# Expert-routing gathers: marking unused and duplicate row slots out of range so the indirect DMA skips them

A Trainium2 kernel in Tile, reviewed for correctness before it was run.

## The reference

~~~python
import math
import jax, jax.numpy as jnp
from jax import lax
import numpy as np
D_MODEL = 1024
BATCH = 1
SEQ = 512
DEPTH = 1
ROPE_THETA = 500000.0
POS_OFFSET_MAX = 4096
MLA_HEADS = 8
MLA_NOPE = 64
MLA_ROPE = 32
MLA_V = 64
Q_LORA = 256
KV_LORA = 128
ATTN_QBLOCK = 128
MOBA_HEADS = 8
MOBA_HD = 64
MOBA_ROT = MOBA_HD // 4
MOBA_BLOCK = 256
MOBA_TOPK = 3
MOBA_QCHUNK = 128
MIX_WIDTH = MLA_HEADS * MLA_V + MOBA_HEADS * MOBA_HD
IN_COLS = Q_LORA + KV_LORA + MLA_ROPE + 3 * MOBA_HEADS * MOBA_HD
N_EXPERTS = 32
MOE_TOPK = 4
D_FF = 1024
SWIGLU_LIMIT = 7.0
SWIGLU_ALPHA = 1.702
MOE_BLOCK = 128
DN_ALPHA = (2.0 * DEPTH) ** 0.25
DN_BETA = (8.0 * DEPTH) ** -0.25
kernel_name = 'hymba_mla_moba_gptoss_deepnorm'
def _rms_norm(x, g, eps=1e-6):
    xf = x.astype(jnp.float32)
    y = xf * lax.rsqrt(jnp.mean(xf * xf, axis=-1, keepdims=True) + eps)
    return (y * g.astype(jnp.float32)).astype(x.dtype)
def _layer_norm(x, g, b, eps=1e-5):
    xf = x.astype(jnp.float32)
    mu = jnp.mean(xf, axis=-1, keepdims=True)
    var = jnp.mean(jnp.square(xf - mu), axis=-1, keepdims=True)
    y = (xf - mu) * lax.rsqrt(var + eps)
    return (y * g.astype(jnp.float32) + b.astype(jnp.float32)).astype(x.dtype)
def _rope_tables(positions, d_rot):
    inv_freq = ROPE_THETA ** (-jnp.arange(0, d_rot, 2, dtype=jnp.float32) / d_rot)
    ang = positions.astype(jnp.float32)[..., None] * inv_freq
    return jnp.cos(ang), jnp.sin(ang)
def _apply_rope(x, cos, sin):
    half = x.shape[-1] // 2
    x1, x2 = x[..., :half], x[..., half:]
    c = cos.astype(x.dtype)
    s = sin.astype(x.dtype)
    return jnp.concatenate([x1 * c - x2 * s, x2 * c + x1 * s], axis=-1)
def _mla(q_lat, kv_lat, k_rope_raw, cos, sin, q_a_norm, w_q_b, kv_a_norm, w_kv_b):
    B, T = q_lat.shape[:2]
    q = (_rms_norm(q_lat, q_a_norm) @ w_q_b).reshape(B, T, MLA_HEADS, MLA_NOPE + MLA_ROPE)
    q_nope = q[..., :MLA_NOPE]
    q_rope = _apply_rope(q[..., MLA_NOPE:], cos[:, :, None, :], sin[:, :, None, :])
    kv = (_rms_norm(kv_lat, kv_a_norm) @ w_kv_b).reshape(B, T, MLA_HEADS, MLA_NOPE + MLA_V)
    k_nope = kv[..., :MLA_NOPE].transpose(0, 2, 1, 3)
    v = kv[..., MLA_NOPE:].transpose(0, 2, 1, 3)
    k_rope = _apply_rope(k_rope_raw, cos, sin)
    nqb = T // ATTN_QBLOCK
    qn_b = q_nope.reshape(B, nqb, ATTN_QBLOCK, MLA_HEADS, MLA_NOPE).transpose(1, 0, 3, 2, 4)
    qr_b = q_rope.reshape(B, nqb, ATTN_QBLOCK, MLA_HEADS, MLA_ROPE).transpose(1, 0, 3, 2, 4)
    scale = 1.0 / math.sqrt(MLA_NOPE + MLA_ROPE)
    kpos = jnp.arange(T)
    def q_block(args):
        i, qn_i, qr_i = args
        s = (jnp.einsum('bhqd,bhkd->bhqk', qn_i, k_nope)
             + jnp.einsum('bhqd,bkd->bhqk', qr_i, k_rope)).astype(jnp.float32) * scale
        qpos = i * ATTN_QBLOCK + jnp.arange(ATTN_QBLOCK)
        s = jnp.where(kpos[None, :] <= qpos[:, None], s, -jnp.inf)
        p = jax.nn.softmax(s, axis=-1).astype(v.dtype)
        return jnp.einsum('bhqk,bhkd->bhqd', p, v)
    out = lax.map(q_block, (jnp.arange(nqb), qn_b, qr_b))
    return out.transpose(1, 0, 3, 2, 4).reshape(B, T, MLA_HEADS * MLA_V)
def _moba(q, k, v, cos, sin):
    B, T = q.shape[:2]
    H, d = MOBA_HEADS, MOBA_HD
    q = q.reshape(B, T, H, d)
    k = k.reshape(B, T, H, d)
    v = v.reshape(B, T, H, d)
    c4, s4 = cos[:, :, None, :], sin[:, :, None, :]
    q = jnp.concatenate([_apply_rope(q[..., :MOBA_ROT], c4, s4), q[..., MOBA_ROT:]], axis=-1)
    k = jnp.concatenate([_apply_rope(k[..., :MOBA_ROT], c4, s4), k[..., MOBA_ROT:]], axis=-1)
    q, k, v = (t.transpose(0, 2, 1, 3) for t in (q, k, v))
    nb = -(-T // MOBA_BLOCK)
    lp = nb * MOBA_BLOCK
    pad = ((0, 0), (0, 0), (0, lp - T), (0, 0))
    kblk = jnp.pad(k, pad).reshape(B, H, nb, MOBA_BLOCK, d)
    vblk = jnp.pad(v, pad).reshape(B, H, nb, MOBA_BLOCK, d)
    kmean = jnp.mean(kblk.astype(jnp.float32), axis=3)
    gate = jnp.einsum('bhtd,bhnd->bhtn', q.astype(jnp.float32), kmean)
    cur = jnp.arange(T) // MOBA_BLOCK
    gate = jnp.where(jnp.arange(nb)[None, :] < cur[:, None], gate, -jnp.inf)
    k_sel = min(MOBA_TOPK, nb)
    _, sel = lax.top_k(gate, k_sel)
    nqc = T // MOBA_QCHUNK
    q_items = q.reshape(B, H, nqc, MOBA_QCHUNK, d).transpose(0, 2, 1, 3, 4).reshape(B * nqc, H, MOBA_QCHUNK, d)
    sel_items = sel.reshape(B, H, nqc, MOBA_QCHUNK, k_sel).transpose(0, 2, 1, 3, 4).reshape(B * nqc, H, MOBA_QCHUNK, k_sel)
    scale = 1.0 / math.sqrt(d)
    hidx = jnp.arange(H)[:, None, None]
    def chunk(args):
        j, qc, selc = args
        b = j // nqc
        c = j % nqc
        kb = kblk[b]
        vb = vblk[b]
        ks = kb[hidx, selc]
        vs = vb[hidx, selc]
        qpos = c * MOBA_QCHUNK + jnp.arange(MOBA_QCHUNK)
        valid = jnp.arange(k_sel)[None, :] < (qpos // MOBA_BLOCK)[:, None]
        s_sel = jnp.einsum('hqd,hqkpd->hqkp', qc, ks).astype(jnp.float32) * scale
        s_sel = jnp.where(valid[None, :, :, None], s_sel, -jnp.inf).reshape(H, MOBA_QCHUNK, k_sel * MOBA_BLOCK)
        own = (c * MOBA_QCHUNK) // MOBA_BLOCK
        kown = lax.dynamic_index_in_dim(kb, own, axis=1, keepdims=False)
        vown = lax.dynamic_index_in_dim(vb, own, axis=1, keepdims=False)
        kpos = own * MOBA_BLOCK + jnp.arange(MOBA_BLOCK)
        s_own = jnp.einsum('hqd,hpd->hqp', qc, kown).astype(jnp.float32) * scale
        s_own = jnp.where(kpos[None, :] <= qpos[:, None], s_own, -jnp.inf)
        p = jax.nn.softmax(jnp.concatenate([s_sel, s_own], axis=-1), axis=-1).astype(vs.dtype)
        p_sel = p[..., :k_sel * MOBA_BLOCK].reshape(H, MOBA_QCHUNK, k_sel, MOBA_BLOCK)
        p_own = p[..., k_sel * MOBA_BLOCK:]
        return (jnp.einsum('hqkp,hqkpd->hqd', p_sel, vs)
                + jnp.einsum('hqp,hpd->hqd', p_own, vown))
    out = lax.map(chunk, (jnp.arange(B * nqc), q_items, sel_items))
    return out.reshape(B, nqc, H, MOBA_QCHUNK, d).transpose(0, 1, 3, 2, 4).reshape(B, T, H * d)
def _moe(x, w_router, b_router, w_gate, b_gate, w_up, b_up, w_down, b_down):
    B, T, D = x.shape
    n_tok = B * T
    xf = x.reshape(n_tok, D)
    logits = (xf @ w_router + b_router).astype(jnp.float32)
    top_vals, top_idx = lax.top_k(logits, MOE_TOPK)
    gates = jax.nn.softmax(top_vals, axis=-1)
    n_asg = n_tok * MOE_TOPK
    e_flat = top_idx.reshape(n_asg).astype(jnp.int32)
    order = jnp.argsort(e_flat, stable=True)
    sorted_e = e_flat[order]
    counts = jnp.bincount(e_flat, length=N_EXPERTS).astype(jnp.int32)
    padded = (counts + MOE_BLOCK - 1) // MOE_BLOCK * MOE_BLOCK
    pad_end = jnp.cumsum(padded).astype(jnp.int32)
    pad_start = pad_end - padded
    grp_start = (jnp.cumsum(counts) - counts).astype(jnp.int32)
    rank = jnp.arange(n_asg, dtype=jnp.int32) - grp_start[sorted_e]
    dest_sorted = (pad_start[sorted_e] + rank).astype(jnp.int32)
    dest = jnp.zeros((n_asg,), jnp.int32).at[order].set(dest_sorted)
    n_rows = n_asg + N_EXPERTS * MOE_BLOCK
    n_blk = n_rows // MOE_BLOCK
    row_tok = jnp.full((n_rows,), n_tok, jnp.int32).at[dest_sorted].set((order // MOE_TOPK).astype(jnp.int32))
    blk_start = jnp.arange(n_blk, dtype=jnp.int32) * MOE_BLOCK
    blk_expert = jnp.clip(jnp.searchsorted(pad_end, blk_start, side='right'), 0, N_EXPERTS - 1)
    x_pad = jnp.concatenate([xf, jnp.zeros((1, D), xf.dtype)], axis=0)
    def expert_block(args):
        e, rows = args
        xb = x_pad[rows]
        g = jnp.minimum(xb @ w_gate[e] + b_gate[e], SWIGLU_LIMIT)
        u = jnp.clip(xb @ w_up[e] + b_up[e], -SWIGLU_LIMIT, SWIGLU_LIMIT)
        h = g * jax.nn.sigmoid(SWIGLU_ALPHA * g) * (u + 1.0)
        return h @ w_down[e] + b_down[e]
    y_rows = lax.map(expert_block, (blk_expert, row_tok.reshape(n_blk, MOE_BLOCK))).reshape(n_rows, D)
    y = jnp.einsum('nk,nkd->nd', gates.astype(x.dtype), y_rows[dest.reshape(n_tok, MOE_TOPK)])
    return y.reshape(B, T, D)
def setup_inputs(seed: int = 0) -> dict:
    key = jax.random.key(seed)
    ks = jax.random.split(key, 32)
    L, D = DEPTH, D_MODEL
    nrm = jax.random.normal
    sD = D ** -0.5
    x = nrm(ks[0], (BATCH, SEQ, D), jnp.float32)
    offs = jax.random.randint(ks[1], (BATCH, 1), 0, POS_OFFSET_MAX, dtype=jnp.int32)
    positions = (offs + jnp.arange(SEQ, dtype=jnp.int32)[None, :]).astype(jnp.int32)
    mh = MOBA_HEADS * MOBA_HD
    w_in = jnp.concatenate([
        nrm(ks[2], (L, D, Q_LORA)) * sD,
        nrm(ks[3], (L, D, KV_LORA)) * sD,
        nrm(ks[4], (L, D, MLA_ROPE)) * sD,
        nrm(ks[5], (L, D, mh)) * sD,
        nrm(ks[6], (L, D, mh)) * sD,
        nrm(ks[7], (L, D, mh)) * sD * DN_BETA,
    ], axis=-1)
    q_a_norm = 1.0 + 0.01 * nrm(ks[8], (L, Q_LORA))
    w_q_b = nrm(ks[9], (L, Q_LORA, MLA_HEADS * (MLA_NOPE + MLA_ROPE))) * Q_LORA ** -0.5
    kv_a_norm = 1.0 + 0.01 * nrm(ks[10], (L, KV_LORA))
    wk_b = nrm(ks[11], (L, KV_LORA, MLA_HEADS, MLA_NOPE)) * KV_LORA ** -0.5
    wv_b = nrm(ks[12], (L, KV_LORA, MLA_HEADS, MLA_V)) * KV_LORA ** -0.5 * DN_BETA
    w_kv_b = jnp.concatenate([wk_b, wv_b], axis=-1).reshape(L, KV_LORA, MLA_HEADS * (MLA_NOPE + MLA_V))
    w_o = nrm(ks[13], (L, MIX_WIDTH, D)) * MIX_WIDTH ** -0.5 * DN_BETA
    ln1_g = 1.0 + 0.01 * nrm(ks[14], (L, D))
    ln1_b = 0.01 * nrm(ks[15], (L, D))
    w_router = nrm(ks[16], (L, D, N_EXPERTS)) * sD
    b_router = 0.01 * nrm(ks[17], (L, N_EXPERTS))
    w_gate = nrm(ks[18], (L, N_EXPERTS, D, D_FF)) * sD
    b_gate = 0.01 * nrm(ks[19], (L, N_EXPERTS, D_FF))
    w_up = nrm(ks[20], (L, N_EXPERTS, D, D_FF)) * sD
    b_up = 0.01 * nrm(ks[21], (L, N_EXPERTS, D_FF))
    w_down = nrm(ks[22], (L, N_EXPERTS, D_FF, D)) * D_FF ** -0.5 * DN_BETA
    b_down = 0.01 * nrm(ks[23], (L, N_EXPERTS, D))
    ln2_g = 1.0 + 0.01 * nrm(ks[24], (L, D))
    ln2_b = 0.01 * nrm(ks[25], (L, D))
    return {'x': x, 'positions': positions, 'w_in': w_in, 'q_a_norm': q_a_norm, 'w_q_b': w_q_b,
            'kv_a_norm': kv_a_norm, 'w_kv_b': w_kv_b, 'w_o': w_o, 'ln1_g': ln1_g, 'ln1_b': ln1_b,
            'w_router': w_router, 'b_router': b_router, 'w_gate': w_gate, 'b_gate': b_gate,
            'w_up': w_up, 'b_up': b_up, 'w_down': w_down, 'b_down': b_down,
            'ln2_g': ln2_g, 'ln2_b': ln2_b}
def reference(x, positions, w_in, q_a_norm, w_q_b, kv_a_norm, w_kv_b, w_o, ln1_g, ln1_b,
              w_router, b_router, w_gate, b_gate, w_up, b_up, w_down, b_down, ln2_g, ln2_b):
    cos_a, sin_a = _rope_tables(positions, MLA_ROPE)
    cos_b, sin_b = _rope_tables(positions, MOBA_ROT)
    o1 = Q_LORA
    o2 = o1 + KV_LORA
    o3 = o2 + MLA_ROPE
    mh = MOBA_HEADS * MOBA_HD
    h = x
    for l in range(DEPTH):
        proj = h @ w_in[l]
        a = _mla(proj[..., :o1], proj[..., o1:o2], proj[..., o2:o3], cos_a, sin_a,
                 q_a_norm[l], w_q_b[l], kv_a_norm[l], w_kv_b[l])
        m = _moba(proj[..., o3:o3 + mh], proj[..., o3 + mh:o3 + 2 * mh], proj[..., o3 + 2 * mh:],
                  cos_b, sin_b)
        mix = jnp.concatenate([a, m], axis=-1) @ w_o[l]
        h = _layer_norm(DN_ALPHA * h + mix, ln1_g[l], ln1_b[l])
        ffn = _moe(h, w_router[l], b_router[l], w_gate[l], b_gate[l], w_up[l], b_up[l], w_down[l], b_down[l])
        h = _layer_norm(DN_ALPHA * h + ffn, ln2_g[l], ln2_b[l])
    return h
_drawn_inputs = setup_inputs
def setup_inputs(seed=0):
    import zlib
    import numpy as np
    out = dict(_drawn_inputs(seed))
    spreads = {}
    factors = {'q_a_norm': 8.0,
     'kv_a_norm': 8.0,
     'ln1_g': 9.886,
     'ln1_b': 8.532,
     'b_router': 12.41,
     'b_gate': 28.864,
     'b_up': 30.264,
     'b_down': 38.344,
     'ln2_g': 185.303,
     'ln2_b': 182.339}
    for name, (base, spread) in spreads.items():
        noise = np.random.default_rng([zlib.crc32(name.encode()), seed]).standard_normal(out[name].shape)
        drawn = base * np.exp(spread * noise) if base else spread * noise
        out[name] = __import__('jax').numpy.asarray(drawn.astype(out[name].dtype))
    for name, factor in factors.items():
        out[name] = (out[name] * factor).astype(out[name].dtype)
    return out
~~~

## The kernel before

This version passed the check below.

Parts that the change does not touch are left out, as marked.

~~~python
import math
from contextlib import ExitStack
import numpy as np
import concourse.bass as bass
import concourse.tile as tile
from concourse import mybir
from concourse._compat import with_exitstack
F32 = mybir.dt.float32
F32R = mybir.dt.float32r
BF16 = mybir.dt.bfloat16
I32 = mybir.dt.int32
AF = mybir.ActivationFunctionType
ALU = mybir.AluOpType
AX = mybir.AxisListType
PSUM = bass.MemoryType.PSUM
DRAM = bass.MemoryType.DRAM
P = 128
T = 512
NT = T // P
D = 1024
KD = D // P
E = 32
FF = 1024
DN_ALPHA = 2.0 ** 0.25
NLARGE = 16
NFIX = 2
NEG = -1.0e30
NBMAX = 64
NWARM = 32
RANK_OF_STEP = [0, 1]
# ... lines 31 to 33 left out
LARGE = [r < NLARGE for r in RANK_OF_STEP]
NXTRA = 9
XTRA0, XTRA1 = 10, 181
_C = {}
def _const_array():
    cols = []
    def put(name, a):
        a = np.asarray(a, np.float32)
        off = sum(c.shape[1] for c in cols)
        _C[name] = (off, a.shape[1])
        cols.append(a)
    p = np.arange(P)
    put("ident", np.eye(P))
    put("iota", np.tile(np.arange(T)[None, :], (P, 1)))
    ia = (500000.0 ** (-np.arange(0, 32, 2) / 32.0)).astype(np.float32)
    ib = (500000.0 ** (-np.arange(0, 16, 2) / 16.0)).astype(np.float32)
    put("invrow", np.tile(np.concatenate([ia, ib])[None, :], (P, 1)))
    put("invT", (np.where(p % 32 < 16, -1.0, 1.0) * ia[p % 16])[:, None])
    tb = np.zeros((P, 2 * NT), np.float32)
    tb[:, :NT] = p[:, None]
    tb[:, NT:] = (np.arange(NT) * P)[None, :]
    put("tokid", tb)
    key = (E - 1 - np.arange(E)).astype(np.float32)
    for i in range(NFIX):
        key[i] += 200000.0 + 50000.0 * (NFIX - i)
    put("keyrow", np.tile(key[None, :], (P, 1)))
    put("keycol", key[p % E][:, None])
    put("eid", (p % E)[:, None])
    seq = np.asarray(RANK_OF_STEP, np.float32)
    sb = np.full((P, 2 * E), -1.0, np.float32)
    sb[96:128, 0:E] = seq
    sb[0:32, E:] = seq
    sb[64:96, E:] = seq
    put("seqblk", sb)
    put("seqrow", np.tile(seq[None, :], (P, 1)))
    put("iodup", np.tile(np.concatenate([np.arange(64)] * 2 + [np.arange(64, 96)] * 4)[None, :], (P, 1)))
    pad = np.stack([T + p % 64, T + 64 + p % 32], 1)
    put("padrow", pad)
    put("padidx", np.stack([2 * pad[:, 0] + p // 64, 4 * pad[:, 1] + p // 32], 1))
    put("rowmul", np.tile(np.array([[2.0, 4.0]]), (P, 1)))
    put("j64", np.tile((64.0 * np.arange(8))[None, :], (P, 1)))
    return np.ascontiguousarray(np.concatenate(cols, 1))
CONST = _const_array()
def _const_bf16():
    import ml_dtypes
    p = np.arange(P)
    a = np.concatenate([np.eye(P), np.where(p[None, :] <= p[:, None], 0.0, NEG), p[:, None] < p[None, :],
                        np.ones((P, P))], 1)
    return np.ascontiguousarray(a.astype(ml_dtypes.bfloat16))
CONSTB = _const_bf16()
@with_exitstack
def kernel_body(ctx: ExitStack, tc: tile.TileContext, a: dict, out: bass.AP, dbg=None):
    nc = tc.nc
    dbg = dbg or {}
    V, S, G, PE = nc.vector, nc.scalar, nc.gpsimd, nc.tensor
    cp = ctx.enter_context(tc.tile_pool(name="cp", bufs=1))
    ring = ctx.enter_context(tc.tile_pool(name="ring", bufs=8))
    dr = ctx.enter_context(tc.tile_pool(name="dr", bufs=1, space=DRAM))
    def rtile(name, dt=F32):
        return ring.tile([P, 4096], dt, tag="ring", name=name)
    NW = CONST.shape[1]
    x1d = dr.tile([T, D], F32, name="x1d")
    accd = dr.tile([T + 96, D], F32, name="accd")
    accd2, accd4 = accd.rearrange("t (h d) -> (t h) d", h=2), accd.rearrange("t (h d) -> (t h) d", h=4)
    hq, hk = rtile("hq"), rtile("hk")
    hxh, hxl = rtile("hxh", F32R), rtile("hxl", F32R)
    hwk, hpt, hwv, hat = (rtile(n) for n in ("hwk", "hpt", "hwv", "hat"))
    def k8(ap):
        return ap.rearrange("p (k t) -> p k t", k=KD)
    xh, xl, xT, wQ, wK, wV, attnT, qmT, kmT = (k8(t_) for t_ in (hxh, hxl, hq, hat, hwk, hwv, hat, hq, hk))
    wA = hpt[:, 0:3328].rearrange("p (k c) -> p k c", k=KD)
# ... lines 105 to 110 left out
    cst = cp.tile([P, NW], F32, name="cst")
# ... lines 112 to 114 left out
    post = cp.tile([P, NT], I32, name="post")
    gT = cp.tile([P, 3], F32, name="gT")
    cstb = cp.tile([P, 4, P], BF16, name="cstb")
    identb, cmaskb, ustrb, onesb = (cstb[:, i, :] for i in range(4))
    epst = cp.tile([P, 3], F32, name="epst")
    dumm = epst[:, 2:3]
    tokc = cp.tile([P, NT - 1, 3], BF16, name="tokc")
# ... lines 122 to 142 left out
    pp = ctx.enter_context(tc.tile_pool(name="pp", bufs=8, space=PSUM))
    def bank(name):
        return pp.tile([P, 512], F32, tag="b", name=name)
    wsrc = cp.tile([P, P], BF16, name="wsrc")
# ... lines 147 to 150 left out
    pE = tc.alloc_tile_pool(name="pE", bufs=1, side="right")
    qkT = pE.tile([P, 8, T], F32, name="qkT")
    vmo = pE.tile([P, NT, 512], F32, name="vmo")
    pB = tc.alloc_tile_pool(name="pB", bufs=1)
    def wsplit(src, n, name):
        h = pB.tile([P, 512], F32R, tag="wh", name="h" + name, bufs=3)
        l = pB.tile([P, 512], F32R, tag="wl", name="l" + name, bufs=3)
# ... lines 158 to 160 left out
    def proj_k(ps, k, h, l, n, ts_=range(NT)):
        for t in ts_:
            o = ps[t][:, 0:n]
            tt = slice(t * P, (t + 1) * P)
            PE.matmul(o, xh[:, k, tt], h[:, 0:n], start=(k == 0), stop=False)
            PE.matmul(o, xh[:, k, tt], l[:, 0:n], start=False, stop=False)
            PE.matmul(o, xl[:, k, tt], h[:, 0:n], start=False, stop=(k == KD - 1))
    INV2PI = 1.0 / (2.0 * math.pi)
    MAGIC = 12582912.0
# ... lines 170 to 184 left out
    cs = pB.tile([P, 2, NT, 24], F32, name="cs")
    posf = pB.tile([P, NT], F32, name="posf")
    ang = pB.tile([P, NT, 24], F32, name="ang")
    nb0 = pB.tile([P, NT, 24], F32, name="nb0")
# ... lines 189 to 199 left out
    cosT = pB.tile([P, T], F32, name="cosT")
    pjA = [bank(f"pjA{t}") for t in range(NT)]
    tq = trig()
    for k in range(KD):
        if k == 0:
            h, l = wsplit(wA[:, k, :], 416, f"A{k}")
        for ts_ in (slice(0, 256), slice(256, 512)) if k == 0 else (slice(0, 512),):
            S.copy(xh[:, k, ts_], xT[:, k, ts_])
            V.tensor_tensor(xl[:, k, ts_], xT[:, k, ts_], xh[:, k, ts_].bitcast(F32), ALU.subtract)
# ... lines 209 to 211 left out
        if k >= 3:
            next(tq, None)
    prep_done = [False]
    class Proj:
        def __init__(self):
# ... lines 217 to 254 left out
        def evac(self, ci, t, ps):
# ... lines 256 to 258 left out
            tok = pB.tile([P, 512], F32, tag="tok", name=f"tok{ci}_{t}", bufs=4)
            S.activation(tok, ps, AF.Copy, scale=0.125 if ci == 0 else 1.0)
            tv = tok.rearrange("p (h d) -> p h d", h=8)
            u = pB.tile([P, 8, 2, 8], F32, tag="ropu", name=f"ru{ci}_{t}")
            w_ = pB.tile([P, 8, 2, 8], F32, tag="ropw", name=f"rw{ci}_{t}")
# ... lines 264 to 279 left out
    lat = pB.tile([P, NT, 416], F32, tag="lat", name="lat")
    latH = pB.tile([P, 3, T], F32R, name="latH")
    junk = pB.tile([P, 256], BF16, name="junk")
    ss = pB.tile([P, 2, NT], F32, name="ss")
    kro = pB.tile([P, NT, 4, 32], F32, name="kro")
    krt = pB.tile([P, 4, NT, 16], F32, name="krt")
    SC_A = 1.0 / math.sqrt(96.0)
# ... lines 287 to 325 left out
    def vsplit(src, tag, name):
        v = pB.tile([P, 2, 512], F32R, tag=tag, name=name)
        vs = v if len(src.shape) == 2 else v.rearrange("p s (k c) -> p s k c", k=2)
        S.copy(vs[:, 0], src)
        V.tensor_tensor(vs[:, 1], src, vs[:, 0].bitcast(F32), ALU.subtract)
        return vs
    def mm3(ps, hi, lo, h, l, first, last):
        PE.matmul(ps, hi, h, start=first, stop=False)
        PE.matmul(ps, hi, l, start=False, stop=False)
        PE.matmul(ps, lo, h, start=False, stop=last)
    pts = []
    for t in range(NT):
# ... lines 338 to 344 left out
    latL = pB.tile([P, 3, T], F32R, tag="lat", name="latL")
# ... lines 346 to 367 left out
    for h in range(8):
# ... lines 369 to 374 left out
        if h % 2 == 0:
            j = h // 2 + 1
            vq = vsplit(wqb[:, :, 256 * j:256 * j + 256] if j < 4 else wkvb[:, 512:1024], ("pb", "vw")[j % 2], f"vq{j}")
        S.copy(qmT[0:64, h, :], ps[0:64])
        qrt = hpt[:, 512 * (h % 4):512 * (h % 4) + 512]
# ... lines 380 to 394 left out
    class Unit:
# ... lines 396 to 402 left out
        def scores(self):
# ... lines 404 to 407 left out
            for s in range(2):
                lo = 64 * s
                if mla:
                    PE.matmul(sc[s][:, :n], qmT[0:96, 2 * pr + s, qs], kmT[0:96, 2 * pr + s, :n],
                              start=True, stop=False)
                else:
                    PE.matmul(sc[s][:, :n], qkT[lo:lo + 64, pr - 4, qs], qkT[lo:lo + 64, pr, :n],
                              start=True, stop=False)
            for s in range(2):
                PE.matmul(sc[s][:, i * P:n], identb, cmaskb, start=False, stop=True)
            nmrs = pool.tile([P, 4], F32, tag="nm", name="nm" + tg, bufs=3)
            self.nm, self.rs = nmrs[:, 0:2], nmrs[:, 2:4]
            self.pb = pb0 if self.un % 2 else pool.tile([P, 2, T], F32, tag="pb", name="pb" + tg)
# ... lines 421 to 430 left out
        def trans(self):
            n, i = self.n, self.i
            self.PT = PTb[self.un % 2]
            for s in range(2):
# ... lines 435 to 437 left out
                if s == 0:
                    V.tensor_copy(self.PT[:, s, 0:n], pt[:, 0:n])
                else:
                    S.copy(self.PT[:, s, 0:n], pt[:, 0:n])
        def av(self):
            pr, i = self.pr, self.i
            pv = bank("av" + self.tg)
            v, hh = (vml, pr) if pr < 4 else (vmo, pr - 4)
            for j in range(i + 1):
                for s in range(2):
# ... lines 448 to 452 left out
    def run_units(units, fill):
        for u in units:
            p1, p2_ = pipe
            u.scores()
            if p1 is not None:
                p1.trans()
            fill(u, 0)
            if p2_ is not None:
                p2_.av()
            u.norm()
# ... lines 463 to 466 left out
    NSK = 3
# ... lines 468 to 477 left out
    def mix(t, k):
# ... lines 479 to 481 left out
        for h in range(2):
            hs = slice(512 * h, 512 * h + 512)
            if k < NSK and t in (1, 2):
                aH, aL = (a_[:, k, (t - 1) * P:t * P] for a_ in atHL)
                mm3(ps[h], aH, aL, woHL[0][:, k, hs], woHL[1][:, k, hs], k == 0, False)
                continue
            PE.matmul(ps[h], attnT[:, k, t * P:(t + 1) * P], wo[k // 4][:, k % 4, hs], start=(k == 0),
# ... lines 489 to 492 left out
    def bfill(u, w):
        if u.pr >= 4 or u.i == 3:
# ... lines 495 to 498 left out
            if u.pr >= 4 and w and u.pr < 7:
                mix(0, u.pr - 4)
        else:
            pj.adv(1)
    run_units([Unit(pr, i, pB) for pr, i in seqB], bfill)
    pB.release()
    accp = ctx.enter_context(tc.tile_pool(name="accp", bufs=1))
    xtra = ctx.enter_context(tc.tile_pool(name="xtra", bufs=1))
    def xtile(name):
        return xtra.tile([P, 4096], F32, tag="x", name=name)
    acc = xtile("acc").rearrange("p (t d) -> p t d", t=NT)
    RT = accp.tile([P, NT, 5, E], BF16, name="RT")
    PG = accp.tile([P, NT, 2 * E], F32, name="PG")
    TTr = accp.tile([P, T], F32R, name="TT")
    TT = TTr.bitcast(F32)
    psel = accp.tile([96, E], BF16, name="psel")
    ordi = accp.tile([1, E], I32, name="ordi")
    nbi = accp.tile([1, 1], I32, name="nbi")
    cnt = accp.tile([P, E + 1], F32, name="cnt")
    rank = accp.tile([P, 1], F32, name="rank")
    capc = accp.tile([P, 1], F32, name="capc")
    nbc = accp.tile([P, 1], F32, name="nbc")
    b3 = accp.tile([96, 2, FF], BF16, name="b3")
    br = accp.tile([P, E], F32, name="br")
    tsn = accp.tile([P, NT, 2], F32, name="tsn")
    xgA = accp.tile([P, KD, 96], F32, name="xgA")
    v0 = accp.tile([P, 6], F32, name="v0")
    sel0 = accp.tile([96, 1], BF16, name="sel0")
    maskd = accp.tile([P, NT, 4, E], BF16, name="maskd")
    pg = accp.tile([P, NT, 4, E], F32, name="pg")
    p2 = tc.alloc_tile_pool(name="p2", bufs=1)
    lng = p2.tile([P, 2, D], F32, name="lng")
    wr = p2.tile([P, KD, E], F32, name="wr")
# ... lines 532 to 541 left out
    def mat64(ps, xt, w, sel, brow, rot=0, ks=range(KD), st=True):
        for k in ks:
            for c in range(2):
                hf = c ^ rot
                PE.matmul(ps[64 * c:64 * c + 64, :], xt[:, k, 0:64], w[k // 4][:, k % 4, hf * 512:(hf + 1) * 512],
                          start=(st and k == 0), stop=(k == KD - 1 and brow is None))
        if brow is not None and ks[-1] == KD - 1:
            for c in range(2):
                PE.matmul(ps[64 * c:64 * c + 64, :], sel.to_broadcast([96, 64]), brow[:, c * 512:(c + 1) * 512],
                          start=False, stop=True)
    def mat32(o, xt, w, sel, brow, ks=range(KD)):
        for k in ks:
            for c in range(4):
                PE.matmul(o[32 * c:32 * c + 32, :], xt[:, k, 64:96], w[k // 4][:, k % 4, c * 256:(c + 1) * 256],
                          start=(k == 0), stop=False)
        if ks[-1] == KD - 1:
            for c in range(4):
                PE.matmul(o[32 * c:32 * c + 32, :], sel.to_broadcast([96, 32]), brow[:, c * 256:(c + 1) * 256],
                          start=False, stop=True)
    def load_acc(t):
        nc.sync.dma_start(acc[:, t, :], a["x"][t * P:(t + 1) * P, :])
# ... lines 563 to 567 left out
    lnb = p2.tile([P, KD], F32, name="lnb")
# ... lines 569 to 577 left out
    def wload(src, e, name, nchunk=1, halves=(0, 1)):
# ... lines 579 to 586 left out
        return ts
    e0 = bass.ds(0, 1)
    early = [wload(a["w_gate"], e0, "wg0")]
    def load_u0():
# ... lines 591 to 609 left out
    oh0 = p2.tile([P, NT - 1, 64], BF16, name="oh0")
    ohx = p2.tile([P, 32], F32, name="ohx")
    sel32 = p2.tile([P, E], F32, name="sel32")
    m0 = p2.tile([P, 1], BF16, name="m0")
# ... lines 614 to 623 left out
    def gen_ln(t):
        z = acc[:, t, :]
        st = p2.tile([P, 2, 6], F32, tag="lnst", name=f"lnst{t}", bufs=2)
        mv = p2.tile([P, 2], F32, tag="lnmv", name=f"lnmv{t}", bufs=2)
        nb = p2.tile([P, 1], F32, tag="lnnb", name=f"lnnb{t}", bufs=2)
# ... lines 629 to 645 left out
        x1 = x1s[t] = p2.tile([P, D], F32, tag="x1", name=f"x1_{t}")
# ... lines 647 to 665 left out
        lg = p2.tile([P, E], F32, tag="lg", name=f"lg{t}")
# ... lines 667 to 669 left out
        mx = p2.tile([P, 8], F32, tag="mx8", name=f"mx8{t}")
        mi = p2.tile([P, 8], mybir.dt.uint32, tag="mi8", name=f"mi8{t}")
        tv = p2.tile([P, 4], F32, tag="tv", name=f"tv{t}")
        ts, nv0 = tsn[:, t, 0:1], tsn[:, t, 1:2]
        mif = p2.tile([P, 4], F32, tag="mif", name=f"mif{t}")
        eq = p2.tile([P, 4, E], F32, tag="eq", name=f"eq{t}")
# ... lines 676 to 695 left out
        for t2 in range(t):
            PE.matmul(ppx, onesb, maskd[:, t2, 0, :], start=False, stop=(t2 == t - 1))
        V.scalar_tensor_tensor(pg[:, t, 3, :], ppx, 1.0, maskd[:, t, 0, :], ALU.add, ALU.mult)
        if t < NT - 1:
# ... lines 700 to 704 left out
        if t < NT - 1:
            V.tensor_scalar(va, pos0, 64.0, 32.0, ALU.is_ge, ALU.mult)
            V.tensor_tensor(pos0, pos0, va, ALU.add)
        else:
            V.tensor_scalar(va, p0, 33.0, v0[:, 1:2], ALU.is_ge, ALU.mult)
            V.tensor_scalar(vb, p0, 0.5, 64.0, ALU.is_ge, ALU.mult)
# ... lines 711 to 720 left out
    wdv = a["w_down"][e0].rearrange("o (p k) f -> p (o k f)", p=P)
    e1 = bass.ds(1, 1)
    w64 = bank
    def ln(t, n=1):
# ... lines 725 to 731 left out
    FILL = {
# ... lines 733 to 750 left out
    def gather_early():
# ... lines 752 to 756 left out
        i0 = p2.tile([64, 1], F32, name="i0")
        ii0 = p2.tile([64, 1], I32, name="ii0")
        V.tensor_reduce(i0, px0[0:64, 0:2], AX.X, ALU.add)
        V.tensor_copy(ii0, i0)
        xg = p2.tile([P, 2, T], F32, tag="pb", name="xg0").rearrange("p a b -> p (a b)")
        G.indirect_dma_start(out=xg[0:64], out_offset=None, in_=x1d[0:(NT - 1) * P, :],
                             in_offset=bass.IndirectOffsetOnAxis(ap=ii0, axis=0))
        V.tensor_copy(v0[:, 0:1], px0[:, 8:9])
        V.tensor_scalar(v0[:, 1:2], v0[:, 0:1], -64.0, 0.0, ALU.add, ALU.max)
        return xg
    def rows64(xg):
        xv = xg.rearrange("n (p k) -> n k p", k=KD)
        for h in range(2):
            pt = ps_tr(f"pxg0{h}")
            for j in range(4):
                PE.transpose(pt[:, j, 0:64], xv[0:64, 4 * h + j, :], ident[0:64, 0:64])
            if h == 0:
                S.copy(xgA[:, 0:4, 0:64], pt[:, :, 0:64])
            else:
                V.tensor_copy(xgA[:, 4:8, 0:64], pt[:, :, 0:64])
    u7, u6 = pipe
# ... lines 778 to 796 left out
    for h in range(2):
        hs = slice(512 * h, 512 * h + 512)
        ps = mixps[3][h]
        PE.matmul(ps, attnT[:, 7, 3 * P:4 * P], wo[1][:, 3, hs], start=False, stop=True)
        z = acc[:, 3, hs]
        V.scalar_tensor_tensor(z, z, DN_ALPHA, ps, ALU.mult, ALU.add)
# ... lines 803 to 808 left out
    ln(3, 2)
    S.activation(dumm, epst[:, 0:1], AF.Exp)
    G.tensor_copy(RT[:, :, 0, :], tk[:, 0:NT].unsqueeze(2).to_broadcast([P, NT, E]))
    G.tensor_copy(RT[:, :, 1, :], tk[:, NT:].unsqueeze(2).to_broadcast([P, NT, E]))
    g64(0, 1, 2)
    pu0 = bank("pu0")
    mat64(pu0, xgA, early[1], sel0, None, ks=range(0, 1))
    ln(3)
    next1[0] += wload(a["w_gate"], e1, "wg1", halves=(1,))
    g64(3)
    ln(3)
    g64(4)
    ln(3)
    g64(5)
    ln(3)
    g64(6)
    x3v = x1s[NT - 1].rearrange("n (p k) -> n k p", k=KD)
    px3 = shb[NT - 1]
    for k in range(KD):
        PE.matmul(px3[:, 32 * k:32 * k + 32], x3v[:, k, :], ohx, start=(k == 0), stop=(k == KD - 1))
    S.copy(xgA[:, :, 64:96], px3[:, 0:256].rearrange("p (k n) -> p k n", k=KD))
    g64(7)
    for _ in lns[3]:
        pass
    p2.release()
    pE.release()
    p3 = ctx.enter_context(tc.tile_pool(name="p3", bufs=1))
    xgB = p3.tile([P, KD, 96], F32, name="xgB")
    bd3 = p3.tile([96, D], F32R, name="bd3")
    def bdown_load():
        b = p3.tile([P, D], F32, tag="xg", name="bds")[0:E]
        nc.sync.dma_start(b, a["b_down"])
        return b
    def bdown_prep(b):
        S.copy(bd3[0:32], b)
        S.copy(bd3[64:96], b)
        V.tensor_tensor(bd3[32:64], b, bd3[0:32].bitcast(F32), ALU.subtract)
    def route_oh(n, posc, large):
        No = 256 if large else 128
        oh = p3.tile([P, NT, 256], BF16, tag="oh", name=f"oh{n}")
        V.tensor_tensor(oh[:, :, 0:No], C("iodup")[:, 0:No].unsqueeze(1).to_broadcast([P, NT, No]),
                        posc.to_broadcast([P, NT, No]), ALU.is_equal)
        return oh
    def route_tiles(n):
        xs = p3.tile([P, 2, 8], F32, tag="xs", name=f"xs{n}", bufs=3)
        ix = p3.tile([P, 2], F32, tag="ix", name=f"ix{n}", bufs=4)
        gt = p3.tile([P, 2], F32, tag="gt", name=f"gt{n}", bufs=4)
        ii = p3.tile([P, 1], I32, tag="ii", name=f"ii{n}", bufs=3)
        return xs, ix, gt, ii
    def route_mm(px, oh, rhs_t, large, lo, hi):
        for c in range(2 if large else 1):
            for t in range(NT):
                PE.matmul(px[:, 8 * c + lo:8 * c + hi], oh[:, t, 128 * c:128 * c + 128], rhs_t(t),
                          start=(t == 0), stop=(t == NT - 1))
    def gather(n, ii, ix, large):
        if large:
            V.tensor_copy(ii[0:64], ix[0:64, 0:1])
            V.tensor_copy(ii[64:P], ix[64:P, 1:2])
        else:
            V.tensor_copy(ii, ix[:, 0:1])
        xg = p3.tile([P, D], F32, tag="xg", name=f"xg{n}")
        G.indirect_dma_start(out=xg, out_offset=None, in_=x1d,
                             in_offset=bass.IndirectOffsetOnAxis(ap=ii, axis=0))
        return xg
    def route_info(n, oh, rhs_t, large):
        px = ps_tr(f"px{n}").rearrange("p a b -> p (a b)")
        route_mm(px, oh, rhs_t, large, 0, 5)
        nx = 2 if large else 1
        xs, ix, gt, ii = route_tiles(n)
        V.tensor_copy(xs[:, 0:nx, 0:5], px[:, 0:16].rearrange("p (a b) -> p a b", a=2)[:, 0:nx, 0:5])
        V.tensor_tensor(ix[:, 0:nx], xs[:, 0:nx, 0], xs[:, 0:nx, 1], ALU.add)
        V.tensor_reduce(gt[:, 0:nx], xs[:, 0:nx, 2:5], AX.X, ALU.add)
        return ii, ix, gt
    def route_tokens(n, oh):
        px = bank(f"pxt{n}")
        route_mm(px, oh, lambda t: RT[:, t, 0:2, n], True, 0, 2)
        xs, ix, gt, ii = route_tiles(n)
        V.tensor_copy(xs[:, :, 0:2], px[:, 0:16].rearrange("p (a b) -> p a b", a=2)[:, :, 0:2])
        V.tensor_tensor(ix, xs[:, :, 0], xs[:, :, 1], ALU.add)
        return xs, gather(n, ii, ix, True), ix, gt
    def route_gates(n, oh, xs, xg, ix, gt):
        px = bank(f"pxw{n}")
        route_mm(px, oh, lambda t: RT[:, t, 2:5, n], True, 2, 5)
        V.tensor_copy(xs[:, :, 2:5], px[:, 0:16].rearrange("p (a b) -> p a b", a=2)[:, :, 2:5])
        V.tensor_reduce(gt, xs[:, :, 2:5], AX.X, ALU.add)
        return xg, ix, gt
    def route(n, oh, rhs_t, large):
        ii, ix, gt = route_info(n, oh, rhs_t, large)
        return gather(n, ii, ix, large), ix, gt
    def route_pair(n, oh):
        px = bank(f"px{n}")
        for c in range(2):
            for t in range(NT):
                PE.matmul(px[:, 8 * c:8 * c + 5], oh[:, t, 128 * c:128 * c + 128], RT[:, t, :, n + c],
                          start=(t == 0), stop=(t == NT - 1))
        xs, ix, gt, ii = route_tiles(n)
        V.tensor_copy(xs[:, :, 0:5], px[:, 0:16].rearrange("p (a b) -> p a b", a=2)[:, :, 0:5])
        V.tensor_tensor(ix, xs[:, :, 0], xs[:, :, 1], ALU.add)
        V.tensor_reduce(gt, xs[:, :, 2:5], AX.X, ALU.add)
        V.tensor_copy(ii[0:64], ix[0:64, 0:1])
        V.tensor_copy(ii[64:128], ix[64:128, 1:2])
        xg = p3.tile([P, D], F32, tag="xg", name=f"xg{n}")
        G.indirect_dma_start(out=xg, out_offset=None, in_=x1d,
                             in_offset=bass.IndirectOffsetOnAxis(ap=ii, axis=0))
        return [(xg, ix[:, c:c + 1], gt[:, c:c + 1]) for c in range(2)]
    def load_x(n, xg, large):
        r0 = 64 if n == E - 1 else 0
        Cn = 96 if large else 64
        xgT = (xgA, xgB)[n % 2]
        xv = xg.rearrange("n (p k) -> n k p", k=KD)
        for h in range(2):
            pt = ps_tr(f"pxg{n}{h}")
            for j in range(4):
                PE.transpose(pt[:, j, 0:Cn], xv[r0:r0 + Cn, 4 * h + j, :], ident[r0:r0 + Cn, r0:r0 + Cn])
            S.copy(xgT[:, 4 * h:4 * h + 4, 0:Cn], pt[:, :, 0:Cn])
        return xgT
    def matd32(ps, ht, wd, ks):
        for k in ks:
            for c in range(4):
                PE.matmul(ps[32 * c:32 * c + 32, 0:256], ht[:, k, :], wd[k // 4][:, k % 4, c * 256:(c + 1) * 256],
                          start=(k == 0), stop=(k == KD - 1))
    def swi_g1(n, pgt, N):
        g = p3.tile([P, N], F32, tag=f"g{N}", name=f"g{n}")
        sg = p3.tile([P, 512], F32, tag="sg", name=f"sg{n}")[:, 0:N]
# ... lines 933 to 937 left out
    def swi_u(n, g, pup, N):
        u = p3.tile([P, 512], F32, tag="sg", name=f"u{n}") if N == 512 else \
            p3.tile([P, N], F32, tag=f"u{N}", name=f"u{n}")
# ... lines 941 to 943 left out
    def combine_single(n, t, yo, ix):
        cb = ps_cb(f"cs{n}_{t}")
        ohp = p3.tile([P, P], F32R, tag="ohz", name=f"ohs{n}_{t}")
# ... lines 947 to 954 left out
    def emit_split(pd, gt, name):
        y = p3.tile([P, 2, 512], F32R, tag="gb", name=name)
        S.activation(y[:, 0, :], pd, AF.Copy, scale=gt[:, 0:1])
        V.scalar_tensor_tensor(y[:, 1, :], pd, gt[:, 0:1], y[:, 0, :].bitcast(F32), ALU.mult, ALU.subtract)
        return y
    def transpose_h(n, h):
        hT = p3.tile([P, KD, 64], F32, tag="hT", name=f"hT{n}")
# ... lines 962 to 966 left out
    def transpose_h32(n, h32):
        hT3 = p3.tile([P, KD, 32], F32, tag="hT3", name=f"hT3{n}")
# ... lines 969 to 975 left out
    class Step:
        def __init__(self, n):
            self.n, self.large, self.sel = n, LARGE[n], psel[:, n:n + 1]
            self.wg = self.wu = self.wd = self.xt = self.ix = self.gt = self.y = None
        def gate0(self):
            self.pg = ps_gu(f"pg{self.n}")
            mat64(self.pg, self.xt, self.wg, self.sel, b3[:, 0, :], ks=range(0, 4))
        def gate1(self):
            if self.large:
                self.pgz = ps_gu(f"pgz{self.n}")
                mat32(self.pgz[:, 0:256], self.xt, self.wg, self.sel, b3[:, 0, :])
            mat64(self.pg, self.xt, self.wg, self.sel, b3[:, 0, :], ks=range(4, KD))
            if self.large:
                self.gz, sgz = swi_g1(f"z{self.n}", self.pgz[:, 0:256], 256)
                swi_g2(self.gz, sgz)
            self.g, sg = swi_g1(self.n, self.pg, 512)
            swi_g2(self.g, sg)
        def up(self):
            if self.large:
                puz = ps_gu(f"puz{self.n}")
                mat32(puz[:, 0:256], self.xt, self.wu, self.sel, b3[:, 1, :])
# ... lines 997 to 1000 left out
        def trans(self):
            self.hT = transpose_h(self.n, self.h)
            if self.large:
                self.hT3 = transpose_h32(self.n, self.h32)
        def down(self):
            self.pd = ps_gu(f"pd{self.n}")
            mat64(self.pd, self.hT, self.wd, None, None)
            if self.large:
                self.pd2 = ps_gu(f"pd2{self.n}")
                matd32(self.pd2, self.hT3, self.wd, range(KD))
        def emit(self):
            emit_rows(self, self.pd, self.pd2 if self.large else None)
        def store(self):
            nx = 2 if self.large else 1
            sx = p3.tile([P, 2], F32, tag="sx", name=f"sx{self.n}", bufs=2)
            si = p3.tile([P, 2], I32, tag="si", name=f"si{self.n}", bufs=2)
            c = slice(0, nx)
            V.tensor_tensor(sx[:, c], self.ix[:, c], C("padrow")[:, c], ALU.subtract)
            V.scalar_tensor_tensor(sx[:, c], self.gt[:, c], 0.0, sx[:, c], ALU.is_gt, ALU.mult)
            V.tensor_tensor(sx[:, c], sx[:, c], C("rowmul")[:, c], ALU.mult)
            V.tensor_tensor(si[:, c], sx[:, c], C("padidx")[:, c], ALU.add)
            for i, (dst, lo, hi) in enumerate(((accd2, 0, 512), (accd4, 512, 768))[0:nx]):
                G.indirect_dma_start(out=dst, out_offset=bass.IndirectOffsetOnAxis(ap=si[:, i:i + 1], axis=0),
                                     in_=self.y[:, lo:hi], in_offset=None, compute_op=ALU.add)
    def emit_rows(st, pd, pd2):
        st.y = p3.tile([P, 768], F32, tag="yr", name=f"y{st.n}", bufs=2)
        S.activation(st.y[:, 0:512], pd, AF.Copy, scale=st.gt[:, 0:1])
        if pd2 is not None:
            S.activation(st.y[:, 512:768], pd2[:, 0:256], AF.Copy, scale=st.gt[:, 1:2])
        st.store()
    def large_tail(st, g, gz, sgz, pu_, puz, ig, mid2, mid3, mid4, end):
# ... lines 1032 to 1047 left out
        mid4()
        st.ix, st.gt = ig[-2:]
        matd32(pd2, hT3, wd, range(4, KD))
        emit_rows(st, pd, pd2)
# ... lines 1052 to 1058 left out
    def overflow(nv):
        tbd = dr.tile([NBMAX, P, 10], F32, name="tbd")
# ... lines 1061 to 1092 left out
        for t in range(NT):
# ... lines 1094 to 1096 left out
            for r in (0, 64):
                pb_ = ps_gu(f"ovb{t}{r}")
                PE.matmul(pb_[:, 0:NBMAX], TT[r:r + 32, t * P:(t + 1) * P], ind[r:r + 32], start=True, stop=True)
                if r == 0:
                    V.tensor_copy(tb[:, :, 4 + t], pb_[:, 0:NBMAX])
                else:
                    V.tensor_tensor(tb[:, :, 4 + t], tb[:, :, 4 + t], pb_[:, 0:NBMAX], ALU.add)
        nc.sync.dma_start(tbd.rearrange("b p f -> p b f"), tb)
        with tc.For_i(0, nv, 1) as i:
            row = p3.tile([P, 10], F32, name="ovrow")
            nc.sync.dma_start(row, tbd[bass.ds(i, 1)].rearrange("o p f -> p (o f)"))
            ei = p3.tile([1, 1], I32, name="ovei")
            V.tensor_copy(ei, row[0:1, 9:10])
            e = nc.sync.value_load(ei, min_val=0, max_val=E - 1)
            es = bass.ds(e, 1)
            sel = p3.tile([96, 1], BF16, name="ovsel")
            V.tensor_copy(sel, row[0:96, 8:9])
            rt = p3.tile([P, NT, 5], BF16, name="ovrt")
            gr_ = p3.tile([P, NT], F32, name="ovgr")
# ... lines 1116 to 1121 left out
            V.tensor_copy(rt[:, :, 4], gr_)
            xg, ix, gt = route(100, route_oh(100, row[:, 0:NT].unsqueeze(2), False), lambda t: rt[:, t, :], False)
            xt = load_x(100, xg, False)
            pg_ = ps_gu("ovpg")
            ov_mat(pg_, xt, a["w_gate"], es, sel, b3[:, 0, :])
# ... lines 1127 to 1132 left out
            ov_mat(pd, hT, a["w_down"], es, None, None)
            yo = emit_split(pd, gt, "yo")
            for t in range(NT):
                combine_single(100, t, yo, ix)
    wes = {}
    def wl(st, what):
        s = st.n
        if s not in wes:
            e = nc.sync.value_load(ordi[0:1, s:s + 1], min_val=0, max_val=E - 1)
            wes[s] = bass.ds(e, 1)
        setattr(st, what, wload(a["w_gate" if what == "wg" else "w_up" if what == "wu" else "w_down"],
                                wes[s], f"{what}{s}"))
    def load_last(st):
# ... lines 1146 to 1153 left out
        for h in range(2):
            for c0, c1 in ((0, 2048), (2048, 4096)) if h == 0 else ((0, 2048), (2048, 3072), (3072, 4096)):
                nc.sync.dma_start(ds[h][:, c0:c1], sv["w_down"][:, 4096 * h + c0:4096 * h + c1])
        st.wu, st.wd = ([t_.rearrange("p (k f) -> p k f", k=4) for t_ in ts] for ts in (us, ds))
# ... lines 1158 to 1160 left out
    def rstep(s, oh):
        return route(s, oh, lambda t: RT[:, t, :, s], LARGE[s])
    bds = bdown_load()
    scr = xgB.rearrange("p a b -> p (a b)")
    scr_off = [0]
# ... lines 1166 to 1210 left out
    lp = p3.tile([P, 20], F32, name="lp")
# ... lines 1212 to 1231 left out
    def late_pe():
# ... lines 1233 to 1236 left out
        for t in range(NT):
            PE.matmul(pe[:, t:t + 1], ustrb, memb[:, t:t + 1], start=True, stop=(t == 0))
            for t2 in range(t):
                PE.matmul(pe[:, t:t + 1], onesb, memb[:, t2:t2 + 1], start=False, stop=(t2 == t - 1))
        for t in range(NT):
            PE.matmul(pe[:, 8:9], onesb, memb[:, t:t + 1], start=(t == 0), stop=(t == NT - 1))
# ... lines 1243 to 1253 left out
    def ln2_stats(t):
        st = p3.tile([P, 2, 6], F32, tag="lnst", name=f"lnst2{t}", bufs=2)
        mv = p3.tile([P, 2], F32, tag="lnmv", name=f"lnmv2{t}", bufs=4)
        nb = p3.tile([P, 2], F32, tag="lnnb", name=f"lnnb2{t}", bufs=4)
# ... lines 1258 to 1287 left out
    def step_last(st, ixp, ylast):
        n, xt, sel, wg, wu, wd, ix, gt = st.n, st.xt, st.sel, st.wg, st.wu, st.wd, st.ix, st.gt
        sm = p3.tile([P, 256], F32, tag="u256", name="lsm")
        pavg, hfc, pm, mvl, mus, dl, sd, idf = (sm[:, o:o + w] for o, w in (
            (0, P), (128, 1), (129, 1), (130, 2), (132, 2), (134, 1), (135, 1), (136, 1)))
        idx = p3.tile([P, 1], I32, name="idx")
        stl = p3.tile([P, 6], F32, name="stl")
        ohl = p3.tile([P, NT, P], F32R, tag="ohz", name="ohl")
        V.tensor_scalar(ohl.rearrange("p a b -> p (a b)"), iota, ixp[:, 0:1], None, ALU.is_equal)
        def comb(t):
            cb = ps_cb(f"cl{t}")
            for c in range(2):
                r = slice(64 * c, 64 * c + 64)
                PE.matmul(cb[c], TTr[0:96, t * P:(t + 1) * P], bd3[:, c * 512:(c + 1) * 512], start=True, stop=False)
                for pi in range(2):
                    PE.matmul(cb[c], ohl[r, t, :], ylast[r, pi, :], start=False, stop=(pi == 1))
            for c in range(2):
                av = acc[:, t, c * 512:(c + 1) * 512]
# ... lines 1306 to 1317 left out
        V.tensor_scalar(pavg, C("iodup")[:, 0:P], pm, 0.5, ALU.is_equal, ALU.mult)
        V.scalar_tensor_tensor(g, g, gt[:, 0:1], sg, ALU.mult, ALU.mult)
        S.copy(tailbuf[32:64, 0:2 * D], tailbuf[0:32, 0:2 * D])
        S.copy(tailbuf[64:128, 0:2 * D], tailbuf[0:64, 0:2 * D])
        def rows(ts):
            for t in ts:
                for c in range(2):
                    PE.matmul(pd[64 * c:64 * c + 64, :], ohf[:, t, :], acc[:, t, c * 512:(c + 1) * 512],
                              start=(t == 0), stop=False)
        later = []
        comb(2)
# ... lines 1329 to 1340 left out
        u = p3.tile([P, 512], F32, tag="sg", name=f"u{n}")
        hT = p3.tile([P, KD, 64], F32, tag="hT", name=f"hT{n}")
# ... lines 1343 to 1348 left out
        for i in range(2):
# ... lines 1350 to 1353 left out
            S.copy(hTv[:, :, js, :], pt[:, js, :].rearrange("p j (c n) -> p c j n", c=2))
        mat64(pd, hT, wd, None, None, 0, range(KD), False)
        ln2_stats(3)
        ln2_apply(2, "BB", later)
# ... lines 1358 to 1371 left out
        res = p3.tile([P, 512], F32, tag="g512", name="res")
        V.scalar_tensor_tensor(res, pd, mus[:, 0:1], gl[:, 0, :], ALU.subtract, ALU.mult)
        V.reciprocal(sd, sd)
        V.scalar_tensor_tensor(res, res, sd, gl[:, 1, :], ALU.mult, ALU.add)
        G.indirect_dma_start(out=outv, out_offset=bass.IndirectOffsetOnAxis(ap=idx, axis=0), in_=res, in_offset=None)
        S.copy(tailbuf[:, 3584:4096], pd)
        lasti.append(ix)
# ... lines 1379 to 1397 left out
    ohf = p3.tile([P, NT, 64], F32, name="ohf")
# ... lines 1399 to 1401 left out
    def make_oh(n):
        if n < E - 2:
            ohs[n] = roh(n)
        elif n == E - 2:
            oh = ohs[n] = p3.tile([P, NT, 256], BF16, tag="oh", name=f"oh{n}")
# ... lines 1407 to 1411 left out
    def load_rows(n):
        if n < E:
            xg, steps[n].ix, steps[n].gt = routed.pop(n)
            steps[n].xt = load_x(n, xg, LARGE[n])
    def do_route(n):
# ... lines 1417 to 1522 left out
def kernel(**inputs):
# ... lines 1524 to 1528 left out
    aps = {k: nc.dram_tensor(k, v.shape, mybir.dt.from_np(v.dtype), kind="ExternalInput").ap()
           for k, v in arrs.items()}
    o = nc.dram_tensor("out_0_dram", (T, D), F32, kind="ExternalOutput").ap()
# ... lines 1532 to 1536 left out
~~~

## The change

Each expert step gathers up to 96 (large) or 64 (small) token rows of `x1d` into a 128-partition tile. Empty slots and the duplicated upper partitions cost DMA traffic although their results are multiplied by a zero gate or never read. The change adds `4*T` to the index of the duplicated slots, and of the empty ones where `gather` is given `gt`, and gives the indirect DMA in `gather` `bounds_check=T - 1, oob_is_err=False`, so those rows are not transferred. A one-time memset of the first tile under tag `xg` makes whatever remains in skipped rows finite, and the zero gate removes it from the sum.

~~~diff
--- before.py
+++ after.py
@@ -69,8 +69,9 @@
     put("iodup", np.tile(np.concatenate([np.arange(64)] * 2 + [np.arange(64, 96)] * 4)[None, :], (P, 1)))
     pad = np.stack([T + p % 64, T + 64 + p % 32], 1)
     put("padrow", pad)
     put("padidx", np.stack([2 * pad[:, 0] + p // 64, 4 * pad[:, 1] + p // 32], 1))
+    put("dup", 4.0 * T * np.stack([p >= 96, p >= 64], 1))
     put("rowmul", np.tile(np.array([[2.0, 4.0]]), (P, 1)))
     put("j64", np.tile((64.0 * np.arange(8))[None, :], (P, 1)))
     return np.ascontiguousarray(np.concatenate(cols, 1))
 CONST = _const_array()
@@ -835,9 +836,11 @@
     p3 = ctx.enter_context(tc.tile_pool(name="p3", bufs=1))
     xgB = p3.tile([P, KD, 96], F32, name="xgB")
     bd3 = p3.tile([96, D], F32R, name="bd3")
     def bdown_load():
-        b = p3.tile([P, D], F32, tag="xg", name="bds")[0:E]
+        b = p3.tile([P, D], F32, tag="xg", name="bds")
+        G.memset(b, 0.0)
+        b = b[0:E]
         nc.sync.dma_start(b, a["b_down"])
         return b
     def bdown_prep(b):
         S.copy(bd3[0:32], b)
@@ -859,17 +862,24 @@
         for c in range(2 if large else 1):
             for t in range(NT):
                 PE.matmul(px[:, 8 * c + lo:8 * c + hi], oh[:, t, 128 * c:128 * c + 128], rhs_t(t),
                           start=(t == 0), stop=(t == NT - 1))
-    def gather(n, ii, ix, large):
+    def gather(n, ii, ix, gt, large):
+        sk = p3.tile([P, 2], F32, tag="sk", name=f"sk{n}", bufs=2)
+        xg = p3.tile([P, D], F32, tag="xg", name=f"xg{n}")
+        if gt is not None:
+            V.tensor_scalar(sk, gt, 0.0, 4.0 * T, ALU.is_le, ALU.mult)
+            V.tensor_tensor(sk, sk, ix, ALU.add)
+        else:
+            sk = ix
+        dup = C("dup")
         if large:
-            V.tensor_copy(ii[0:64], ix[0:64, 0:1])
-            V.tensor_copy(ii[64:P], ix[64:P, 1:2])
+            V.tensor_tensor(ii[0:64], sk[0:64, 0:1], dup[0:64, 0:1], ALU.add)
+            V.tensor_tensor(ii[64:P], sk[64:P, 1:2], dup[64:P, 0:1], ALU.add)
         else:
-            V.tensor_copy(ii, ix[:, 0:1])
-        xg = p3.tile([P, D], F32, tag="xg", name=f"xg{n}")
+            V.tensor_tensor(ii, sk[:, 0:1], dup[:, 1:2], ALU.add)
         G.indirect_dma_start(out=xg, out_offset=None, in_=x1d,
-                             in_offset=bass.IndirectOffsetOnAxis(ap=ii, axis=0))
+                             in_offset=bass.IndirectOffsetOnAxis(ap=ii, axis=0), bounds_check=T - 1, oob_is_err=False)
         return xg
     def route_info(n, oh, rhs_t, large):
         px = ps_tr(f"px{n}").rearrange("p a b -> p (a b)")
         route_mm(px, oh, rhs_t, large, 0, 5)
@@ -884,18 +894,18 @@
         route_mm(px, oh, lambda t: RT[:, t, 0:2, n], True, 0, 2)
         xs, ix, gt, ii = route_tiles(n)
         V.tensor_copy(xs[:, :, 0:2], px[:, 0:16].rearrange("p (a b) -> p a b", a=2)[:, :, 0:2])
         V.tensor_tensor(ix, xs[:, :, 0], xs[:, :, 1], ALU.add)
-        return xs, gather(n, ii, ix, True), ix, gt
+        return xs, gather(n, ii, ix, None, True), ix, gt
     def route_gates(n, oh, xs, xg, ix, gt):
         px = bank(f"pxw{n}")
         route_mm(px, oh, lambda t: RT[:, t, 2:5, n], True, 2, 5)
         V.tensor_copy(xs[:, :, 2:5], px[:, 0:16].rearrange("p (a b) -> p a b", a=2)[:, :, 2:5])
         V.tensor_reduce(gt, xs[:, :, 2:5], AX.X, ALU.add)
         return xg, ix, gt
     def route(n, oh, rhs_t, large):
         ii, ix, gt = route_info(n, oh, rhs_t, large)
-        return gather(n, ii, ix, large), ix, gt
+        return gather(n, ii, ix, gt, large), ix, gt
     def route_pair(n, oh):
         px = bank(f"px{n}")
         for c in range(2):
             for t in range(NT):
~~~

## The check

The check is the build for the chip, then a run in the instruction-level simulator with its race detector on. The run must end, and the outputs must be finite and agree with the reference within bounds. The ways it can end:

A. it passes
B. a data race: two accesses to the same memory (SBUF, PSUM or DRAM) that nothing orders, a PSUM bank conflict among them
C. a semaphore race: a wait that different increments can meet, or an increment or clear that is not ordered with a wait and can change what the wait sees
D. deadlock or hang: instructions wait on each other for ever, whether the build finds the cycle, the simulator stops, or the run times out
E. NaN or inf turns up in an output or on the way
F. wrong values: finite, but they differ from the reference by more than the check allows
G. a read of memory that was never written or still holds another tile's data, or an access out of bounds
H. the build refuses the kernel: no space, an operand or instruction that the hardware rules do not allow, or a check of the builder such as low-precision accumulation
I. the chip stops the program with an error

## The review, before the run

**Index arithmetic.** In the large case rows 0–63 take `ix` column 0 and rows 64–127 take column 1. `iodup` makes rows 96–127 repeats, and `dup[:,0]` is 2048 exactly for `p >= 96`. In the small case rows 64 and up repeat, and `dup[:,1]` covers them. A skipped index is at least 2048 and at most 2048+2048+511, always above `T - 1` = 511. Every value is exact in fp32, and the write to the I32 tile `ii` follows the pattern of `si` in `store`. This is safe.

**Last step.** `load_x` reads rows 64–127 when `n == E - 1`. That tile comes from `route_pair`, which issues its own unbounded gather, so the rows are all written. This is safe.

**Numerics.** A pad row has gate 0, and `store` sends it to a pad row of `accd`. Finite leftovers times zero add nothing. This is safe as arithmetic.

**Ordering.** The memset of `bds`, its load, the copies into `bd3` and the next `xg` tile share one slot, and Tile orders them. `sk` has two slots with short lives. With `gt is None` the `sk` tile is never written and so takes no slot. No semaphore is hand-written. No race or cycle was found.

**Space.** `cst` grows from 1073 to 1075 columns, which is 4292 to 4300 bytes. `sk` adds two tiny slots to `p3`. A refusal for space is unlikely. Hidden lines that load `cst` could depend on offsets, but `C(name)` goes by `_C`.

**Columns of `gt` and `ix` (least trusted).** `route_info` sets `nx = 2 if large else 1` and writes only `ix[:, 0:nx]` and `gt[:, 0:nx]`. For a small expert, column 1 of both fresh `[P, 2]` tiles is never written.

The old `gather` respected this with `V.tensor_copy(ii, ix[:, 0:1])`, and `store` does so with `c = slice(0, nx)`. The new code does not: `V.tensor_scalar(sk, gt, 0.0, 4.0 * T, ALU.is_le, ALU.mult)` reads both columns of `gt`. Then `V.tensor_tensor(sk, sk, ix, ALU.add)` reads both columns of `ix`.

The tags have `bufs=4` and are reused over the steps. Column 1 therefore holds an earlier large expert's value, or nothing at all. Sixteen of the 32 ranks are small. Apart from the final pair they reach this code through `rstep` and `route` with `LARGE[s]` false. Only `sk[:, 0:1]` is used afterwards, so the value would be harmless, but the read itself is of bytes this tile never wrote.

**Rows of `xg`.** The tag `xg` has one slot, and every gather creates a new tile there. The old gather wrote all 128 rows. Now pad slots are left untouched, while `load_x` still transposes `xv[r0:r0 + Cn, ...]`, that is all 96 or 64 rows.

The mean load is 512·4/32 = 64 tokens per expert. Large experts with fewer than 96 tokens and small ones with fewer than 64 should be common, so pads occur. The pad rows still hold the preceding `xg` tile's bytes.

`G.memset(b, 0.0)` writes the `bds` tile and not the later ones. It removes NaN but does not give the bytes to the new tile. The simulator might refuse such a read unless it counts the whole destination of a bounded gather as written. Even then the `gt` and `ix` read remains.

The first gather through `route_tokens` passes `gt=None` and writes rows 0–95, so it is clean. The fault comes at a later `route`.

**Repair.** Slice `sk`, `gt` and `ix` to `0:nx`. For `xg`, either clear each new tile before its gather or use one persistent tile that is initialised once.

Chances: A 9%, B 2%, C 1%, D 1%, E 6%, F 2%, G 75%, H 3%, I 1%.

Forecast: G.

## The result

The version read memory that it had not written, or went out of bounds.

~~~text
RuntimeError: Attempt to read data for sbuf tensor gt2_2940 (id: 286) accessed memory that's potentially conflicting with
  - x1_3_2551 (line 647, id: 246)
~~~

## The repair

A later version passed the same check. Against the failing version:

~~~diff
--- before.py
+++ after.py
@@ -861,20 +861,21 @@
     def route_mm(px, oh, rhs_t, large, lo, hi):
         for c in range(2 if large else 1):
             for t in range(NT):
                 PE.matmul(px[:, 8 * c + lo:8 * c + hi], oh[:, t, 128 * c:128 * c + 128], rhs_t(t),
                           start=(t == 0), stop=(t == NT - 1))
     def gather(n, ii, ix, gt, large):
         sk = p3.tile([P, 2], F32, tag="sk", name=f"sk{n}", bufs=2)
         xg = p3.tile([P, D], F32, tag="xg", name=f"xg{n}")
         if gt is not None:
-            V.tensor_scalar(sk, gt, 0.0, 4.0 * T, ALU.is_le, ALU.mult)
-            V.tensor_tensor(sk, sk, ix, ALU.add)
+            w = slice(0, 2 if large else 1)
+            V.tensor_scalar(sk[:, w], gt[:, w], 0.0, 4.0 * T, ALU.is_le, ALU.mult)
+            V.tensor_tensor(sk[:, w], sk[:, w], ix[:, w], ALU.add)
         else:
             sk = ix
         dup = C("dup")
         if large:
             V.tensor_tensor(ii[0:64], sk[0:64, 0:1], dup[0:64, 0:1], ALU.add)
             V.tensor_tensor(ii[64:P], sk[64:P, 1:2], dup[64:P, 0:1], ALU.add)
         else:
             V.tensor_tensor(ii, sk[:, 0:1], dup[:, 1:2], ALU.add)
         G.indirect_dma_start(out=xg, out_offset=None, in_=x1d,
~~~

## Why

**The fault.** `route_info` sets `nx = 2 if large else 1`. For a small expert it writes only column 0 of its two result tiles: `V.tensor_tensor(ix[:, 0:nx], ...)` and `V.tensor_reduce(gt[:, 0:nx], ...)`. Both tiles are new `[P, 2]` tiles from `route_tiles`, so column 1 is never written.

The earlier `gather` used only `ix[:, 0:1]` in that case and did not see `gt` at all. The change passes `gt` in and works on whole tiles. It runs `V.tensor_scalar(sk, gt, 0.0, 4.0 * T, ALU.is_le, ALU.mult)` and then `V.tensor_tensor(sk, sk, ix, ALU.add)`. The first reads column 1 of `gt`, the second column 1 of `ix`.

**How the message arises.** `gt2` is the `gt` tile that `route_tiles(2)` names `gt{n}`. The pool `p3` is opened after `p2.release()` and `pE.release()`. `x1_3` is the tile of `gen_ln(3)`, allocated from `p2` with `name=f"x1_{t}"`. The message shows that `gt2` lies on bytes that `x1_3` held.

Column 0 of `gt2` became the new tile's when the reduce wrote it. Column 1 still belonged to `x1_3`. The message names no instruction; in the printed code the first to touch it is the `tensor_scalar`, so the refusal is placed there. The read of `ix` in the next line has the same defect and would come after it.

The lines that build the rest of `RANK_OF_STEP` are left out, so that step 2 is a small one is inferred. With `large` true, both columns of `gt2` would have been written, and the repair would have changed nothing for that step.

**The repair.** `w = slice(0, 2 if large else 1)` and the five uses of `[:, w]` limit both instructions to the columns that `route_info` writes. For a large expert, `w` covers both columns and the code acts as before. For a small one, `sk` gets column 0 only, which is all that `V.tensor_tensor(ii, sk[:, 0:1], dup[:, 1:2], ALU.add)` uses.

This is a cure: the unwritten bytes are no longer read, and no filler write was added. All of the printed repair serves this fault. The `dup` constant, the memset of `bds` and the bounded `indirect_dma_start` are unchanged and stand in the version that passed.

**What is not settled.** After the repair, `load_x` may still transpose pad rows of `xg` that the bounded gather skipped. The passing run shows that this did not trip the check with these inputs. It does not show whether the simulator counts the whole destination as written, or how many pad rows were skipped and then read. No run of the bounded gather without the memset is shown.

## On a chip

This fault should do no harm on a chip: in the small case only `sk[:, 0:1]` goes on to `ii`, so the stale column is computed and thrown away. This rests on the code alone; no chip run is shown.

## The review in hindsight

The review chose G and named the cause. The deciding step was to set the written width against the read width: `route_info` "writes only `ix[:, 0:nx]` and `gt[:, 0:nx]`", while the new `gather` "reads both columns of `gt`". It also saw that the stale value would be harmless and that the read itself is the fault, and its proposed slice to `0:nx` is the repair that was made.

Two points were loose. It said column 1 "holds an earlier large expert's value, or nothing at all". The message shows a third case, bytes of a tile from the released pool `p2`.

It also offered the skipped rows of `xg` as a second cause and asked for each new tile to be cleared or for a persistent one. The repaired version does neither and passed, so that part of the advice was not needed for this check. The review had hedged it with "unless it counts the whole destination of a bounded gather as written".

## What to carry to other kernels

When a helper starts to take a whole tile where it used to take a slice, find the writer of that tile and compare the widths on every branch. For a tile sized for the larger case and filled only in part for the smaller one, a vector instruction such as the two here must read it no wider than it was written. That the extra column is discarded later does not help, because the simulator refuses the read itself. A fresh slot may lie on bytes of a pool that was released earlier.
